# A change to a kernel

A Trainium2 kernel in Tile. Each change is traced through the code before it is run; then its result is given, and at the end why.

## The inputs

From the reference program:

~~~python
D_MODEL = 1024
BATCH = 1
SEQ = 512
DEPTH = 1
DEC_BATCH = 1
DEC_SEQ = 64
PAST_LEN = 512
CHUNK = 64
HEAD_DIM = 64
A_HEADS = 8
B_HEADS = 8
IDX_HEADS = 4
IDX_DIM = 64
TOPK_MAX = 256
ROPE_THETA = 500000.0
ROT_DIM = HEAD_DIM // 4
Q_BLOCK = 128
N_GROUPS = 4
EXPERTS_PER_GROUP = 8
N_EXPERTS = N_GROUPS * EXPERTS_PER_GROUP
TOP_K_EXPERTS = 2
D_EXPERT = 256
N_BRANCHES = 2
RMS_EPS = 1e-6
A_WIDTH = A_HEADS * HEAD_DIM
B_WIDTH = B_HEADS * HEAD_DIM
IN_WIDTH = 3 * A_WIDTH + IDX_HEADS * IDX_DIM + IDX_DIM + IDX_HEADS + 3 * B_WIDTH + N_BRANCHES * D_MODEL
kernel_name = 'hybrid_dsa_stickbreak_hmoe_stream_step'
_drawn_inputs = setup_inputs
def setup_inputs(seed: int = 0) -> dict:
    key = jax.random.key(seed)
    ks = jax.random.split(key, 26)
    def nrm(k, shape, scale=1.0):
        return jax.random.normal(k, shape, jnp.float32) * scale
    return {
        'x_prompt': nrm(ks[0], (BATCH, SEQ, D_MODEL)),
        'x_sample': nrm(ks[1], (DEC_BATCH, DEC_SEQ, D_MODEL)),
        'cache_a_k': nrm(ks[2], (DEPTH, DEC_BATCH, PAST_LEN, A_HEADS, HEAD_DIM)),
        'cache_a_v': nrm(ks[3], (DEPTH, DEC_BATCH, PAST_LEN, A_HEADS, HEAD_DIM)),
        'cache_a_kidx': nrm(ks[4], (DEPTH, DEC_BATCH, PAST_LEN, IDX_DIM)),
        'cache_b_k': nrm(ks[5], (DEPTH, DEC_BATCH, PAST_LEN, B_HEADS, HEAD_DIM)),
        'cache_b_v': nrm(ks[6], (DEPTH, DEC_BATCH, PAST_LEN, B_HEADS, HEAD_DIM)),
        'c_prompt': nrm(ks[7], (BATCH, D_MODEL)),
        'c_sample': nrm(ks[8], (DEC_BATCH, D_MODEL)),
        'w_ada': nrm(ks[9], (DEPTH, D_MODEL, 6 * D_MODEL), 0.5 * D_MODEL ** -0.5),
        'b_ada': nrm(ks[10], (DEPTH, 6 * D_MODEL), 0.02),
        'norm1_g': 1.0 + nrm(ks[11], (DEPTH, D_MODEL), 0.02),
        'w_in': nrm(ks[12], (DEPTH, D_MODEL, IN_WIDTH), D_MODEL ** -0.5),
        'qnorm_g': 1.0 + nrm(ks[13], (DEPTH, HEAD_DIM), 0.02),
        'knorm_g': 1.0 + nrm(ks[14], (DEPTH, HEAD_DIM), 0.02),
        'w_up_a': nrm(ks[15], (DEPTH, A_WIDTH, D_MODEL), A_WIDTH ** -0.5),
        'w_up_b': nrm(ks[16], (DEPTH, B_WIDTH, D_MODEL), B_WIDTH ** -0.5),
        'w_out': nrm(ks[17], (DEPTH, D_MODEL, D_MODEL), D_MODEL ** -0.5),
        'norm2_g': 1.0 + nrm(ks[18], (DEPTH, D_MODEL), 0.02),
        'w_rg': nrm(ks[19], (DEPTH, D_MODEL, N_GROUPS), D_MODEL ** -0.5),
        'b_rg': nrm(ks[20], (DEPTH, N_GROUPS), 0.01),
        'w_re': nrm(ks[21], (DEPTH, D_MODEL, N_EXPERTS), D_MODEL ** -0.5),
        'b_re': nrm(ks[22], (DEPTH, N_EXPERTS), 0.01),
        'w_e_gate': nrm(ks[23], (DEPTH, N_EXPERTS, D_MODEL, D_EXPERT), D_MODEL ** -0.5),
        'w_e_up': nrm(ks[24], (DEPTH, N_EXPERTS, D_MODEL, D_EXPERT), D_MODEL ** -0.5),
        'w_e_down': nrm(ks[25], (DEPTH, N_EXPERTS, D_EXPERT, D_MODEL), D_EXPERT ** -0.5),
    }
def setup_inputs(seed=0):
    import zlib
    import numpy as np
    out = dict(_drawn_inputs(seed))
    spreads = {}
    factors = {'cache_a_k': 2.903,
     'cache_a_kidx': 2.841,
     'cache_b_k': 8.0,
     'cache_b_v': 3.18,
     'norm1_g': 2.896,
     'qnorm_g': 8.0,
     'knorm_g': 2.926,
     'norm2_g': 5.411,
     'b_rg': 8.0,
     'b_re': 8.0}
    for name, (base, spread) in spreads.items():
        noise = np.random.default_rng([zlib.crc32(name.encode()), seed]).standard_normal(out[name].shape)
        drawn = base * np.exp(spread * noise) if base else spread * noise
        out[name] = jnp.asarray(drawn.astype(out[name].dtype))
    for name, factor in factors.items():
        out[name] = (out[name] * factor).astype(out[name].dtype)
    return out
~~~

## The kernel

This version passes the check below. Parts that the changes do not touch are left out, as marked.

~~~python
from contextlib import ExitStack
import numpy as np
import concourse.bass as bass
import concourse.tile as tile
from concourse import mybir
from concourse._compat import with_exitstack
F32 = mybir.dt.float32
F32R = mybir.dt.float32r
BF = mybir.dt.bfloat16
I32 = mybir.dt.int32
AF = mybir.ActivationFunctionType
ALU = mybir.AluOpType
# ... lines 13 to 17 left out
DEC = 64
PAST = 512
# ... lines 20 to 22 left out
KD = 8
# ... lines 24 to 40 left out
def body(ctx, tc, I, O):
# ... lines 42 to 47 left out
    work = ctx.enter_context(tc.tile_pool(name="work", bufs=2))
# ... lines 49 to 88 left out
    def ada_rows(p, pl):
        m = pl.tile([128, 512], F32, name="modrow", tag="modrow", bufs=1)
        dve.tensor_copy(m, p)
        return m
# ... lines 93 to 111 left out
    def turn_x(t):
        r = rows(t)
        for half in range(2):
            tp = tp_ps("tpx")
            for kk in range(4):
                k = half * 4 + kk
                pe.transpose(tp[:, kk * 128:kk * 128 + r], xt[t][:r, k * 128:(k + 1) * 128], ident[:r, :r])
# ... lines 119 to 123 left out
    def load_ada(q, kk):
        w = wa0[q, kk] = xp.tile([128, 2, 2, 256], F32, name="wa0", tag="raw", bufs=8)
        for i in range(2):
            sp.dma_start(w[:, i], wada[:, 2 * kk + i, 0:2048].rearrange("p (v n) -> p v n", v=2)[:, :, q * 256:(q + 1) * 256])
    ada = {}
    def ada_part(q, kk):
        if kk == 0:
            ada[q] = av_ps("ada0")
        w, p = wa0[q, kk], ada[q]
        for i in range(2):
            k = 2 * kk + i
# ... lines 135 to 156 left out
    def weight_tiles(n, pool_=None, tags=("whi", "wlo"), bufs=2, kk=KD):
        return [(pool_ or w8).tile([128, kk, n], F32R, name=nm, tag=tag, bufs=bufs)
# ... lines 159 to 163 left out
    def split_weights(src, n):
        raw = load_weights(src, n, None, next(slots_))
        hi, lo = weight_tiles(n, kk=src.shape[0] // 128)
# ... lines 167 to 202 left out
    def stacked_sum(p, n):
        u = work.tile([64, 324], F32, name="vsum", tag="vsum")
        act.copy(u[:, :n], p[64:128, :n])
        dve.tensor_add(u[:, :n], p[0:64, :n], u[:, :n])
        return u[:, :n]
    def stacked(p, n, lhs, hi, lo):
# ... lines 209 to 211 left out
        return stacked_sum(p, n)
    pending = []
    def advance():
        for g in list(pending):
            if next(g, True):
                pending.remove(g)
    def flush():
        while pending:
            advance()
# ... lines 221 to 231 left out
    def steps(g, n=99):
        for _ in range(n):
            if next(g, "end") == "end":
                return
    def project(i, handler, banks=(mm_ps, mm_ps)):
        hi, lo = wts.pop(i)
        conv = conv_proj(i + 1)
        for ti, t in enumerate(order):
# ... lines 240 to 247 left out
            if t < 4:
                pending.append(handler(t, p[:, :256]))
            else:
                pending.append(handler(t, stacked(p, 256, lambda k: hT[:, k, HS:HS + 128], hi, lo)))
            advance()
# ... lines 253 to 255 left out
    def do_rope(dst, src, t, nh, eng=dve):
        r = rows(t)
        tab = rope[:r, t, None, :]
        a = Tp.tile([128, 8, 16], F32, name="ra", tag="ra", bufs=2)
        b = Tp.tile([128, 8, 16], F32, name="rb", tag="rb", bufs=2)
        eng.tensor_tensor(a[:r, :nh], src[:, :, 0:16], tab[:, :, 0:16].to_broadcast([r, nh, 16]), op=ALU.mult)
        turned_ = src[:, :, 0:16].rearrange("p h (i c) -> p h i c", i=2)[:, :, ::-1]
        eng.tensor_tensor(b[:r, :nh].rearrange("p h (i c) -> p h i c", i=2), turned_,
                          tab[:, :, 16:32].rearrange("p o (i c) -> p o i c", i=2).to_broadcast([r, nh, 2, 8]), op=ALU.mult)
        eng.tensor_tensor(dst[:, :, 0:16], a[:r, :nh], b[:r, :nh], op=ALU.add)
    def out_rows(o, t, c0, n):
        if t < 4:
            return O[o + "_p"][t * 128:(t + 1) * 128, c0:c0 + n]
        return O[o + "_s"][:, c0:c0 + n]
    def to_T(src, t, c, dst):
        r = rows(t)
        tp = tp_ps("tpq")
        for j in range(2):
            pe.transpose(tp[:, j * 128:j * 128 + r], src[:r, j * 128:(j + 1) * 128], ident[:r, :r])
        evac(t, dst, tp[:, 0:256].rearrange("p (j c) -> p j c", j=2)[:, :, :r])
    def normed_handler(c, gi, out, dst_p, dst_s):
        def f(t, p):
            r = rows(t)
            if t % 2:
                y = work.tile([128, 4, 64], F32, name="yn", tag="yh", bufs=3)
            else:
                y = Wp.tile([128, 4, 64], F32, name="yn", tag="wb", bufs=3)
            src = p[:r].rearrange("p (h d) -> p h d", h=4)
            sq = Tp.tile([128, 4, 64], F32, name="sqh", tag="sqh", bufs=2)
            act.activation(sq[:r], src, AF.Square)
            dve.tensor_mul(y[:r], src, gq[:r, gi, None, :].to_broadcast([r, 4, 64]))
            ss = small.tile([128, 4], F32, name="ssh", tag="ssh")
            dve.reduce_sum(ss[:r], sq[:r], axis=AX.X)
            rs = rstd_of(ss[:r], 4, 1.0 / 64, "rsh")
            yield
            dve.tensor_mul(y[:r], y[:r], rs[:, :, None].to_broadcast([r, 4, 64]))
            do_rope(y[:r], y[:r], t, 4, pool)
            yf = y.rearrange("p h d -> p (h d)")
            if out:
                sp.dma_start(out_rows(out, t, c * 256, 256), yf[:r])
            yield
            if t < 4:
                to_T(yf, t, c, dst_p[:, 2 * c:2 * c + 2, t * 128:t * 128 + 128])
            else:
                to_T(yf, t, c, dst_s[:, 2 * c:2 * c + 2, 512:576])
        return f
    def plain_handler(c, out, dst_p, dst_s):
        def f(t, p):
            r = rows(t)
            y = work.tile([128, 256], F32, name="yp", tag="yh", bufs=3)
            act.copy(y[:r], p[:r])
            if out:
                sp.dma_start(out_rows(out, t, c * 256, 256), y[:r])
            yield
            if t < 4:
                to_T(y, t, c, dst_p[:, 2 * c:2 * c + 2, t * 128:t * 128 + 128])
            else:
                to_T(y, t, c, dst_s[:, 2 * c:2 * c + 2, 512:576])
        return f
    def v_handler(c, out, dst):
        def f(t, p):
            r = rows(t)
            d = dst[:r, t, c * 256:(c + 1) * 256]
            act.copy(d, p[:r])
            sp.dma_start(out_rows(out, t, c * 256, 256), d)
            yield
        return f
    def v_tile(name):
        return Vp.tile([128, KD * 324], F32, name=name, tag="v", bufs=3)[:, 0:NT * 512]
    def qkv_tiles():
        return (Tp.tile([128, 4, NTOK], F32, name="qT", tag="qT"), Tp.tile([128, 4, SEQ], F32, name="kT", tag="kT"),
                Tp.tile([128, 4, PAST + DEC], F32, name="kS", tag="kS"),
                Tp.tile([128, 4, 512], F32, name="vc", tag="vc"))
    def cache_load(src):
        raw = w8.tile([128, 4, 512], F32, name="craw", tag="wa", bufs=1)
        sp.dma_start(raw, src.rearrange("o b (c p) h d -> p (o b c) (h d)", p=128))
        return raw
    def cache_kT(raw, dst):
        for pr in range(4):
            yield
            tp = tp_ps("tpc")
            for c in range(4):
                pe.transpose(tp[:, c * 128:(c + 1) * 128], raw[:, c, pr * 128:(pr + 1) * 128], ident)
            evac(pr, dst[:, pr, 0:512], tp)
# ... lines 340 to 347 stand in the diff
        do_rope(kk[:r, 0:1], kk[:r, 0:1], t, 1)
        do_rope(q[:r], q[:r], t, 4)
        act.copy(kk[:r, 1], kk[:r, 0])
        if t < 4:
            sp.dma_start(O["aki_p"][t * 128:(t + 1) * 128, :], kk[:, 0])
        else:
            sp.dma_start(O["aki_s"], kk[:64, 0])
        yield
        yield
        tp = tp_ps("tpi")
        pe.transpose(tp[:, 0:r], kk[:r].rearrange("p h d -> p (h d)"), ident[:r, :r])
        act.copy(kiT[:, t * 128:t * 128 + 128] if t < 4 else kiS[:, 512:576], tp[:, 0:r])
        to_T(q.rearrange("p h d -> p (h d)"), t, 0, qiT[:, :, t * 128:t * 128 + r])
    def scores(t):
        r = rows(t)
        nk = (t + 1) * 128 if t < 4 else 576
        for h in range(4):
            yield
            j = h % 2
            q = qiT[64 * j:64 * j + 64, h // 2, t * 128:t * 128 + r]
            rel = Xp.tile([128, 576], F32, name="rel", tag="rel", bufs=2)
            parts = ((0, 512), (512, 576)) if t == 4 else ((0, nk),)
            for a, b in parts:
                s = s_ps("sidx")
                kk = kiT[64 * j:64 * j + 64, a:b] if t < 4 else kiS[64 * j:64 * j + 64, a:b]
                pe.matmul(s[:r, :b - a], q, kk, start=True, stop=True)
                act.activation(rel[:r, a:b], s[:r, :b - a], AF.Relu, scale=0.125)
            if h == 0:
                dve.tensor_scalar(acc[t][:r], rel[:r, :nk], wix[:r, t, 0:1], 0.0, op0=ALU.mult, op1=ALU.add)
            else:
                dve.scalar_tensor_tensor(acc[t][:r], rel[:r, :nk], wix[:r, t, h:h + 1], acc[t][:r],
                                         op0=ALU.mult, op1=ALU.add)
        if t < 4:
            dve.memset(acc[t][0:64, nk - 64:nk], SCORE_OUT)
    def choose():
        for i in range(18):
            for t in (4, 3, 2, 1):
                if i < (16 if t < 4 else 18):
                    r = rows(t)
                    m8 = small.tile([128, 8], F32, name="m8", tag="m8")
                    dve.max(m8[:r], acc[t][:r])
                    dve.match_replace(acc[t][:r], m8[:r], acc[t][:r], SCORE_TAKEN)
                    yield
        for t in (4, 3, 2, 1):
# ... lines 392 to 398 stand in the diff
            sp.dma_start(ada_w[n], wada[:, n % KD, 2048 * (n // KD + 1):2048 * (n // KD + 2)])
    def ada_filler(i, k):
        def f():
            if k == 0:
                ada_p[i] = s_ps("adas")
# ... lines 404 to 426 stand in the diff
        for c in range(n):
            pe.transpose(tp[:, c * 128:(c + 1) * 128], E[:, c * 128:(c + 1) * 128], ident)
        PT = Wp.tile([128, 640], F32, name="PT", tag="PT", bufs=3)
        act.copy(PT[:, :nk], tp[:, :nk])
        return PT
    def transposed_s(E):
        PT = Wp.tile([128, 640], F32, name="PT", tag="PT", bufs=3)
        tp = tp_ps("tpe")
        for c in range(4):
            pe.transpose(tp[:, c * 128:(c + 1) * 128], E[:, c * 128:(c + 1) * 128], ident)
        act.copy(PT[:, :512], tp)
        tp = tp_ps("tpe")
        pe.transpose(tp[:64, :128], E[:, 512:576], ident)
        act.copy(PT[:64, 512:640], tp[:64, :128])
        return PT
    def skewed(items, lags=(0, 2, 3)):
        for i in range(len(items) + lags[-1]):
            advance()
            yield i
            for g, lag in enumerate(lags):
                if 0 <= i - lag < len(items):
                    items[i - lag][g]()
    def out_bank(t):
        return (av_ps if t % 2 else mm_ps)("o")
    def mix_prompt(t, qT, kT, v, oT, probs):
        nk = (t + 1) * 128
        st = {}
        def head(c, j):
            def scores():
                s = s_ps("sa")
                pe.matmul(s[:, :nk], qT[64 * j:64 * j + 64, c, t * 128:(t + 1) * 128],
                          kT[64 * j:64 * j + 64, c, 0:nk], start=True, stop=not probs["mask"])
                if probs["mask"]:
                    pe.matmul(s[:, nk - 128:nk], identb, trib[:, 0:128], start=False, stop=True)
                st["e", c, j] = probs["f"](t, nk, [s], 0)
            def turn():
                st["pt", c, j] = transposed(st["e", c, j], nk)
            def values():
                if j == 0:
                    return
                if c == 0:
                    st["o"] = out_bank(t)
                o = st["o"]
                for kc in range(t + 1):
                    for i in range(2):
                        pe.matmul(o[64 * i:64 * i + 64, c * 128:(c + 1) * 128],
                                  v[:, kc, (2 * c + i) * 64:(2 * c + i + 1) * 64],
                                  st["pt", c, i][:, kc * 128:(kc + 1) * 128], start=(kc == 0), stop=(kc == t))
                if c == 3:
                    dve.tensor_copy(oT[:, :, t * 128:(t + 1) * 128], o.rearrange("p (c q) -> p c q", c=4))
            return scores, turn, values
        return [head(c, j) for c in range(4) for j in range(2)]
    def mix_sample(qT, kS, vc, v, oT, probs):
        st = {}
        def first():
            s2 = s_ps("s2")
            for c in range(4):
                for j in range(2):
                    pe.matmul(s2[64 * j:64 * j + 64, c * 64:(c + 1) * 64], qT[64 * j:64 * j + 64, c, 512:576],
                              kS[64 * j:64 * j + 64, c, 512:576], start=True, stop=not probs["mask"])
                if probs["mask"]:
                    pe.matmul(s2[:, c * 64:(c + 1) * 64], identb, trib[:, 128:192], start=False, stop=True)
            st["pre"] = probs["pre"](s2)
        def pair(c):
            def scores():
                if c == 0:
                    first()
                s = s_ps("ss")
                for j in range(2):
                    pe.matmul(s[64 * j:64 * j + 64, :], qT[64 * j:64 * j + 64, c, 512:576],
                              kS[64 * j:64 * j + 64, c, 0:512], start=True, stop=True)
                st["e", c] = probs["f"](4, 576, [s, st["pre"]], c)
            def turn():
                st["pt", c] = transposed_s(st["e", c])
            def values():
                if c == 0:
                    st["o"] = out_bank(4)
                o, PT = st["o"], st["pt", c]
                for kc in range(5):
                    w = 128 if kc < 4 else 64
                    for j in range(2):
                        h = 2 * c + j
                        lhs = vc[:, kc, h * 64:(h + 1) * 64] if kc < 4 else v[0:64, 4, h * 64:(h + 1) * 64]
                        pe.matmul(o[64 * j:64 * j + 64, c * 64:(c + 1) * 64], lhs,
                                  PT[:w, kc * 128 + 64 * j:kc * 128 + 64 * j + 64], start=(kc == 0), stop=(kc == 4))
                if c == 3:
                    dve.tensor_copy(oT[:, :, 512:576], o[:, 0:256].rearrange("p (c q) -> p c q", c=4))
            return scores, turn, values
        return [pair(c) for c in range(4)]
    def softmax_pre(s2):
        x2 = Wp.tile([128, 2, 256], F32, name="x2", tag="pre", bufs=1)
        dve.tensor_copy(x2[:, 0], s2[:, 0:256])
        return x2
    def softmax_probs(t, nk, s, c):
        X = Wp.tile([128, 577], F32, name="X", tag="wa", bufs=3)
        mn = small.tile([128, 2], F32, name="mn", tag="mn")
        n0 = min(nk, 512)
        dve.tensor_tensor_reduce(X[:, :n0], s[0][:, :n0], sel[t][:, :n0], op0=ALU.add, op1=ALU.min,
                                 scale=-0.125, scalar=3.0e38, accum_out=mn[:, 0:1])
        m = mn[:, 0:1]
        if t == 4:
            dve.tensor_tensor_reduce(X[:, 512:576], s[1][:, 0, c * 64:(c + 1) * 64], sel[t][:, 512:576], op0=ALU.add,
                                     op1=ALU.min, scale=-0.125, scalar=mn[:, 0:1], accum_out=mn[:, 1:2])
            m = mn[:, 1:2]
        sm = small.tile([128, 2], F32, name="sm", tag="sm")
        act.activation(X[:, :nk], X[:, :nk], AF.Exp, bias=m, scale=-1.0, accum_out=sm[:, 0:1])
        dve.reciprocal(sm[:, 1:2], sm[:, 0:1])
        dve.tensor_scalar(X[:, :nk], X[:, :nk], sm[:, 1:2], None, op0=ALU.mult)
        return X
    def stick_pre(s2):
        kb = Wp.tile([128, 2, 256], F32, name="kbp", tag="pre", bufs=1)
        act.activation(kb[:, 0], s2[:, 0:256], AF.Sigmoid, scale=-0.125)
        act.activation(kb[:, 1], s2[:, 0:256], AF.Sigmoid, scale=0.125)
        return kb
    def stick_probs(t, nk, s, c):
        K = Wp.tile([128, 577], F32, name="K", tag="wa", bufs=3)
        B = Wp.tile([128, 576], F32, name="B", tag="wb", bufs=3)
        n0 = min(nk, 512)
        act.activation(K[:, :n0], s[0][:, :n0], AF.Sigmoid, scale=-0.125)
        act.activation(B[:, :n0], s[0][:, :n0], AF.Sigmoid, scale=0.125)
        if t == 4:
            pool.tensor_copy(K[:, 512:576], s[1][:, 0, c * 64:(c + 1) * 64])
            pool.tensor_copy(B[:, 512:576], s[1][:, 1, c * 64:(c + 1) * 64])
        pool.memset(K[:, nk:nk + 1], 1.0)
        dve.tensor_tensor_scan(K[:, nk - 1::-1], K[:, nk - 1::-1], zero1.to_broadcast([128, nk]), initial=1.0,
                               op0=ALU.mult, op1=ALU.add)
        dve.tensor_mul(B[:, :nk], B[:, :nk], K[:, 1:nk + 1])
        return B
    pa = {"mask": False, "f": softmax_probs, "pre": softmax_pre}
    pb = {"mask": True, "f": stick_probs, "pre": stick_pre}
    def o_tile(name):
        return v_tile(name)[:, 0:4 * NTOK].rearrange("p (c q) -> p c q", c=4)
    outs = []
    def mixers():
        nonlocal Tp, Xp, Wp, qiT, kiT, kiS
        T_cm, Tp = open_pool(name="Tp", bufs=1)
        qbT, kbT, kbS, vcb = qkv_tiles()
        for t in range(1, 5):
            nk = (t + 1) * 128 if t < 4 else 576
            sel[t] = Tp.tile([128, nk], BF, name=f"sel{t}")
            acc[t] = Tp.tile([128, nk], F32, name=f"acc{t}")
        X_cm, Xp = open_pool(name="Xp", bufs=1)
        qiT = Xp.tile([128, 2, NTOK], F32, name="qiT")
        kiT = Xp.tile([128, SEQ], F32, name="kiT")
        kiS = Xp.tile([128, PAST + DEC], F32, name="kiS")
        act.copy(kiS[:, 0:512], tpk)
# ... lines 573 to 586 stand in the diff
                    next(caches, None)
        steps(caches)
        steps(ranked)
        X_cm.__exit__(None, None, None)
        W_cm, Wp = open_pool(name="Wp", bufs=2)
        ada_load(0)
        fillers.extend(ada_filler(i, k) for i in range(2) for k in range(KD))
        chosen = choose()
        vb = v_tile("vb").rearrange("p (t c) -> p t c", t=NT)
        for i in range(2, 6):
            h = v_handler(i - 2, "bv", vb) if i < 4 else plain_handler(i - 4, None, qbT, qbT)
            for _ in project(i, h):
                steps(chosen, CH[0])
        obT = o_tile("obT")
        va = v_tile("va").rearrange("p (t c) -> p t c", t=NT)
        items = mix_sample(qbT, kbS, vcb, vb, obT, pb)
        for t in range(3, -1, -1):
            items += mix_prompt(t, qbT, kbT, vb, obT, pb)
        values = (g for i in range(6, 8) for g in project(i, v_handler(i - 6, "av", va)))
        for i in skewed(items, LAGB):
            if i % 4 == 3:
                next(values, None)
            steps(chosen, CH[1])
        steps(values)
        steps(chosen)
        qaT, kaT, kaS, vca = qkv_tiles()
        sp.dma_start(vca, I["cache_a_v"].rearrange("o b (c p) h d -> p (o b c) (h d)", p=128))
        for i in range(8, 12):
            h = normed_handler(i - 8, 1, "ak", kaT, kaS) if i < 10 else normed_handler(i - 10, 0, None, qaT, qaT)
            for n, _ in enumerate(project(i, h, (mm_ps, s_ps))):
                if i == 10 and n == 4:
                    kar = cache_load(I["cache_a_k"])
        oaT = o_tile("oaT")
        steps(cache_kT(kar, kaS))
        items = []
        items += mix_prompt(3, qaT, kaT, va, oaT, pa)
        items += mix_sample(qaT, kaS, vca, va, oaT, pa)
        for t in range(3):
            items += mix_prompt(t, qaT, kaT, va, oaT, pa)
        steps(skewed(items, LAGA))
        conv_ = conv_proj(13)
        steps(conv_)
        W_cm.__exit__(None, None, None)
        T_cm.__exit__(None, None, None)
        outs.extend((obT, oaT))
    Tp = Xp = Wp = qiT = kiT = kiS = None
    FILL = (1, 4)
    CH, LAGB, LAGA = (2, 1), (0, 2, 3), (0, 2, 3)
    with tc.manual_schedule(engines=ENG):
        load_x(0)
        sp.dma_start(ident, I["c_ident"])
        load_x(1)
        sp.dma_start(csil[0:8], I["c_prompt"].rearrange("o (k p) -> (o k) p", p=128))
        sp.dma_start(csil[8:16], I["c_sample"].rearrange("o (k p) -> (o k) p", p=128))
        load_x(2)
        sp.dma_start(prow[0:48], I["b_ada"].rearrange("o (k p) -> (o k) p", p=128))
        sp.dma_start(prow[48:56], I["norm1_g"].rearrange("o (k p) -> (o k) p", p=128))
        sp.dma_start(prow[56:64], I["norm2_g"].rearrange("o (k p) -> (o k) p", p=128))
        load_x(3)
        load_ada(0, 0)
        load_ada(0, 1)
        load_x(4)
        load_ada(0, 2)
        load_ada(0, 3)
        hi, lo = wqk = weight_tiles(324, Vp, ("v", "v", "v"), 3)
        raw = Vp.tile([128, KD, 324], F32, name="raw", tag="v", bufs=3)
        wsrc = I["w_in"][0][:, CQI:CQI + 324].rearrange("(k p) n -> p k n", p=128)
        sp.dma_start(raw[:, 0:4], wsrc[:, 0:4])
        for kk in range(4):
            load_ada(1, kk)
        sp.dma_start(raw[:, 4:8], wsrc[:, 4:8])
        square_x(0)
        scale_x(0)
        square_x(1)
        scale_x(1)
        act.activation(csil, csil, AF.Silu)
        turn_x(0)
        square_x(2)
        tpc = tp_ps("tpc")
        pe.transpose(tpc[:, 0:16], csil, ident[0:16, 0:16])
# ... lines 667 to 680 left out
        for kk in range(2):
            ada_part(0, kk)
        turn_x(4)
        for kk in range(2, 4):
            ada_part(0, kk)
        ada_last(0)
        for q in range(2, 4):
            for kk in range(4):
                load_ada(q, kk)
# ... lines 690 to 699 left out
        for q in range(4):
# ... lines 701 to 707 left out
            for i in range(-1, 10 if q < 3 else 5):
# ... lines 709 to 711 left out
                if q < 3 and i == G0[q]:
                    for kk in range(4):
                        ada_part(q + 1, kk)
# ... lines 715 to 747 left out
    for pc in range(4):
        sg = {}
        for nm, g0 in (("a", 0), ("b", 1024)):
            ghi, glo = gw.pop(0) if gw else split_weights(w_in[:, CG + g0 + pc * 256:CG + g0 + pc * 256 + 256], 256)
            for _ in range(2 if pc == 0 else 1):
# ... lines 753 to 792 left out
    def load_out(pc):
        raw = w8.tile([128, KD, 256], F32, name="raw", tag=("raw", "wa")[pc % 2], bufs=1)
        sp.dma_start(raw, w_out[:, pc * 256:(pc + 1) * 256].rearrange("(k p) n -> p k n", p=128))
        raw_out.append(raw)
    def split_out():
# ... lines 798 to 800 left out
        wo.append((hi, lo))
# ... lines 802 to 822 left out
    trif = work.tile([128, 128], F32, name="trif", tag="yh", bufs=3)
# ... lines 824 to 843 left out
    modr = work.tile([32, 128], F32, name="modr", tag="vsum")
# ... lines 845 to 859 left out
    def router_shift():
# ... lines 861 to 864 left out
        crow = work.tile([2, 36], F32, name="crow", tag="vsum")
# ... lines 866 to 881 left out
    def out_add(t, pc, u):
        r = rows(t)
        cs = slice(pc * 256, (pc + 1) * 256)
        tm = work.tile([128, 256], F32, name="tm", tag="yh", bufs=3)
# ... lines 886 to 949 left out
    def halves(t, cut):
# ... lines 951 to 954 left out
        for eng, a, b in ((dve, 0, cut), (pool, cut, D)):
# ... lines 956 to 958 left out
            parts.append((eng, ps_, hv))
# ... lines 960 to 1091 left out
    def ring_tile(k, n, name):
        parts, tag = ring[turnstile[0] % len(ring)]
        turnstile[0] += 1
        if parts == 2:
            return [E1.tile([128, k // 2, n], F32, name=name, tag=tag, bufs=5 if tag == "wy" else 4) for _ in range(2)]
        w = (w8 if parts else E2).tile([128, k, n], F32, name=name, tag=tag, bufs=2 if tag in ("whi", "wlo") else 1)
        return [w[:, a * k // 2:(a + 1) * k // 2] for a in range(2)]
    def expert_tiles(e, tags=None):
        out, todo = [], []
        for i, (nm, src, k, n) in enumerate((("g", wg_, KD, FE), ("u", wu_, KD, FE), ("d", wd_, 2, D))):
# ... lines 1102 to 1108 left out
            out.append(w)
            for a in range(2):
                todo.append((nm, a, w[a], src[:, a * k // 2:(a + 1) * k // 2]))
        return out, todo
    def load(todo):
        for _, _, w, src in todo:
# ... lines 1115 to 1143 left out
    def gathered_T(base, n, oh=None):
        xTs = [Ep.tile([128, KD, 128], F32, name="xT", tag="xT", bufs=3) for _ in range((n + 127) // 128)]
# ... lines 1146 to 1166 left out
    def expert_parts(xT, c0, w, wp, ws, out, gw=None):
# ... lines 1168 to 1175 left out
        sl = work.tile([128, FE], F32, name="sl", tag="yh", bufs=3)
# ... lines 1177 to 1183 left out
        aT = work.tile([128, 2, CAP], F32, name="aT", tag="vsum")
# ... lines 1185 to 1194 left out
        out.append(ye)
# ... lines 1196 to 1201 left out
    def put_rows(ye, idx_ap, e=None):
# ... lines 1203 to 1209 left out
        puts.append(st)
# ... lines 1211 to 1213 left out
    with tc.manual_schedule(engines=ENG):
# ... lines 1215 to 1237 left out
        chain, slot, both = iter(()), iter(()), ((dve, 0, 640), (pool, 640, D))
# ... lines 1239 to 1321 left out
        chain4, slot, weights = choose(4), slots(3), choice_weights()
# ... lines 1323 to 1325 left out
        for _ in range(9):
# ... lines 1327 to 1344 left out
        xTs = [Ep.tile([128, KD, 128], F32, name="xT", tag="xT", bufs=3) for _ in range(2)]
# ... lines 1346 to 1456 left out
def kernel(**inputs):
# ... lines 1458 to 1460 left out
    arrays, I, O = {}, {}, {}
# ... lines 1462 to 1465 left out
        I[n] = nc.dram_tensor("in_" + n, a.shape, mybir.dt.from_np(a.dtype), kind="ExternalInput").ap()
# ... lines 1467 to 1473 left out
    return (y[None, :SEQ], y[None, SEQ:NTOK]) + tuple(r.results[0]["out_" + n] for n, _ in _OUTS[1:])
~~~

## The check

Each version is built for the chip and then run in the instruction-level simulator with its race detector on. The run must end, and the outputs must be finite and agree with the reference within bounds. A version can fail by a data race, a semaphore race, a deadlock, NaN or inf, wrong values, a read of memory that it has not written, or a refusal by the build. The simulator fills memory that was never written with NaN and refuses most reads of bytes that still belong to an earlier tile. Tile gives a tile its slot at its first write; tiles of one tag take their slots in the order in which the code first writes them, while other ready work may be reordered; a deadlock over slots is found when the kernel is built.

## Change 1, to the kernel above

~~~diff
--- before.py
+++ after.py
@@ -340,8 +340,8 @@
     sel, acc = {0: sel0}, {}
     def qk_handler(t, p):
         r = rows(t)
-        q = work.tile([128, 4, 64], F32, name="qk", tag="yh", bufs=3)
-        kk = Tp.tile([128, 2, 64], F32, name="kk", tag="kk", bufs=2)
+        q = Xp.tile([128, 4, 64], F32, name="qk", tag="qk", bufs=5)
+        kk = Xp.tile([128, 2, 64], F32, name="kk", tag="kk", bufs=5)
         act.copy(q[:r], p[:r, 0:256].rearrange("p (h d) -> p h d", h=4))
         act.copy(kk[:r, 0:1], p[:r, None, 256:320])
         act.copy(wix[:r, t, :], p[:r, 320:324])
@@ -392,7 +392,7 @@
             r = rows(t)
             for j in range(1 if t < 4 else 2):
                 dve.tensor_scalar(sel[t][64 * j:64 * j + r], acc[t][:r], -2.0e38, NEG, op0=ALU.is_gt, op1=ALU.mult)
-    ada_p, ada_w = {}, {}
+    ada_p, ada_w, ada_b = {}, {}, {}
     def ada_load(n):
         if n < 2 * KD:
             ada_w[n] = w8.tile([128, 2048], F32, name="wa", tag="wa", bufs=1)
@@ -404,23 +404,29 @@
             ada_step(ada_p[i], ada_w.pop(KD * i + k), k)
             ada_load(KD * i + k + 1)
             if k == KD - 1:
-                ada_finish(i, ada_p[i])
+                pending.append(ada_finish(i, ada_p[i]))
+            if k == KD - 3:
+                ada_bias(i)
         return f
-    def ada_finish(i, p):
-        m = ada_rows(p, Wp)
-        br = Wp.tile([128, 512], F32, name="brow", tag="brow", bufs=1)
+    def ada_bias(i):
+        br = ada_b[i] = Wp.tile([128, 512], F32, name="brow", tag="brow", bufs=1)
         for j in range(4):
             sp.dma_start(br[32 * j:32 * j + 32, :],
                          I["b_ada"][:, 2048 * (i + 1) + 512 * j:2048 * (i + 1) + 512 * (j + 1)].to_broadcast([32, 512]))
-        dve.tensor_add(m, m, br)
+    def ada_finish(i, p):
+        m = ada_rows(p, Wp)
+        dve.tensor_add(m, m, ada_b[i])
         if i == 1:
             g2row = Wp.tile([64, 512], F32, name="g2row", tag="brow", bufs=1)
             for j in range(2):
                 sp.dma_start(g2row[32 * j:32 * j + 32, :],
                              I["norm2_g"][:, 512 * j:512 * (j + 1)].to_broadcast([32, 512]))
+            for _ in range(3):
+                yield
             dve.scalar_tensor_tensor(m[0:64], m[0:64], 1.0, g2row, op0=ALU.add, op1=ALU.mult)
         for g in range(2):
             sp.dma_start(mod_d[g, 2 * i:2 * i + 2, :].rearrange("v (b n) -> (v b) n", b=2), m[16 * g::32, :])
+        yield
     def transposed(E, nk):
         tp = tp_ps("tpe")
         n = nk // 128
@@ -573,14 +579,17 @@
         kbr = cache_load(I["cache_b_k"])
         load_proj(1)
         sp.dma_start(vcb, I["cache_b_v"].rearrange("o b (c p) h d -> p (o b c) (h d)", p=128))
+        turns = []
         for t in order:
             p = first_rows[t][:, :324]
             index_part(t, *wqk, (7, KD))
-            pending.append(qk_handler(t, p if t < 4 else stacked_sum(p, 324)))
-            advance()
+            turns.append(qk_handler(t, p if t < 4 else stacked_sum(p, 324)))
+            steps(turns[-1], 2)
         caches, ranked = cache_kT(kbr, kbS), (g for t in (4, 1, 2, 3) for g in scores(t))
         for i in range(2):
             for n, _ in enumerate(project(i, plain_handler(i, "bk", kbT, kbS))):
+                if i == 0:
+                    steps(turns[n])
                 for _ in range(((0, 0, 3, 3, 3), (3, 3, 3, 3, 3))[i][n]):
                     next(ranked, None)
                 if i == 0 and n < 4:
~~~

### Trace

1. The hunks, in order.
 - Hunk 1: `q` moves from `work` tag "yh" (3 slots) to `Xp` tag "qk" (5 slots). `kk` moves from `Tp` tag "kk" (2 slots) to `Xp` tag "kk" (5 slots). Shapes are unchanged.
 - Hunk 2: adds the dict `ada_b`.
 - Hunk 3: the `b_ada` DMAs move to `ada_bias(i)`, run at k = KD-3 = 5. `ada_finish` becomes a generator in `pending`, with three yields before the `g2row` use when i is 1. Buffers: `Wp` tags "modrow" and "brow" (1 slot each), PSUM tile `ada_p[i]`, DRAM `mod_d`.
 - Hunk 4: index handlers go into `turns`, take two steps in the loop over `order`, and finish at trip n of `project(0, ...)`.

2. Is `Xp` open when `qk_handler` first allocates? `X_cm, Xp = open_pool(name="Xp", bufs=1)` precedes the `for t in order` loop, and `nonlocal ... Xp` rebinds the name that the handler sees. The generator body runs only on `steps(turns[-1], 2)`, so `Xp` is not None there. Closed by those lines.

3. Slots for "qk" and "kk". The five turns allocate five of each tag, one per t. No sixth tile exists, so no slot is waited for. All five `q` and `kk` stay live from the `order` loop into project 0. With the old 3 and 2 slots, the new schedule would have left the fourth `q` waiting for a transpose that comes later in the code. Five removes that cycle.

4. Space. Per partition, `q` is 4*64*4 = 1024 bytes, times 5 = 5120. `kk` is 2*64*4 = 512, times 5 = 2560.
 - `Xp` already held `qiT` 4608, `kiT` 2048, `kiS` 2304 and `rel` 2*2304 = 4608, in all 13568. The new total is 21248.
 - `Wp` opens after `X_cm.__exit__` while `Tp` is still open. It holds "wa" 3*2308, "wb" 3*2304, "PT" 3*2560, "pre" 2048, "modrow" 2048 and "brow" 2048, about 27660.
 - `Xp` stays below what already fits there later, and `Tp` loses 1024. Whether some other pool is open only during `Xp` stands in unprinted lines; nothing printed shows one.

5. How far does a turn get in two steps? The first `next` does the copies, ropes and output DMA, up to the first `yield`. The second goes from the first to the second `yield`, doing nothing. Reads of the PSUM rows `p` and of `stacked_sum`'s "vsum" tile all lie in the first step, as before, so the two "vsum" slots and the `first_rows` banks are released no later than before.

6. Does every turn finish before `Xp` closes? `steps(turns[n])` runs to exhaustion for each n of project 0. The table `((0, 0, 3, 3, 3), (3, 3, 3, 3, 3))[i][n]` has five entries, and `if i == 10 and n == 4` uses a fifth trip, so n runs 0 to 4 and all five finish. `X_cm.__exit__` comes after both projects and after `steps(ranked)`. No leftover handler uses `Xp`.

7. Do the scores read `kiT`, `kiS` or `qiT` before the turns write them? `scores` yields at the start of each head.
 - Calls at n = 2: call 1 pauses, call 2 does t=4 head 0, call 3 does head 1. These need `qiT` of t=4 and `kiS[:, 512:576]`.
 - Calls at n = 3: t=4 head 2, head 3 (then pausing in t=1), and t=1 head 0, which needs `kiT[:, 0:256]` from t = 0 and 1.
 - Calls at n = 4: t=1 heads 1 to 3.
 - In project 1, t = 2 and 3 follow, with all turns done.
 
 So t=4 must be at index 2 or less of `order`, and t = 0 and 1 at index 3 or less. The definition of `order` is left out.

8. What do the printed lines say of `order`? The code writes `for t in order` where `range(NT)` would give the natural sequence, and `ranked` begins with 4, which suits a sequence with 4 early. Against this, the old code finished the last turn at n = 1, just before the first score at n = 2, so the old timing allowed any order. With 4 at index 4, the n = 2 matmul would read unwritten `kiS` columns. This stays open as the main risk; no printed line shows that bad order.

9. Engine order in hunk 4. The tail of a turn is a transpose to "tpi", `act.copy`, then `to_T`. Each wait is on work earlier in the code: `kk` written by the ropes and `act.copy(kk[:r, 1], kk[:r, 0])`, `q` by the copies and rope. Tile derives those semaphores from the accesses. The output DMA and the PE both only read `kk`. The transposes write PSUM and ScalarE (in `to_T` for an odd t VectorE) reads it, as the Trainium skill's PSUM page allows. No cycle follows.

10. `ada_bias` and the single "brow" slot. br0 is written at filler (0,5) and read by `dve.tensor_add(m, m, ada_b[i])` on the first advance after filler (0,7). br1 is written at (1,5), six fillers after (0,7). Could no advance fall between? The filler calls are in left-out lines, but `project` calls `advance()` once per tile, so unless six fillers ran in one tile there is an advance inside six fillers. br1's DMA then waits only on an earlier add. If fillers run more densely, the slot would block, but the printed lines do not show that.

11. `g2row` shares "brow". It is allocated after the add of br1 in the same generator step, so that slot's last reader precedes it in code. `m` stays live over the three yields in "modrow", and m1 takes that slot only after m0's `mod_d` DMAs, issued in `ada_finish(0)`'s first step. All three values exist at the `scalar_tensor_tensor`: `m`, `g2row` rows 0 to 63, and the constant 1.0. Its SBUF inputs are full tiles or slices from partition 0, so they share a start quadrant.

12. PSUM `ada_p[i]` is now held until the next advance rather than released at once. A filler (1,0) in between would want a second `s_ps` slot. The projections in that stretch use `(mm_ps, mm_ps)`, so the other scores slot is free of them. The slot count of `s_ps` is not printed, but the mixers pipeline with it, and the first tile is released on an advance within the same project tile or the next.

13. Does `ada_finish(1)` complete before `mod_d` is read and `Wp` closes? It needs four advances to reach its DMAs. `skewed` advances once per item, and projects 8 to 11 add twenty more. The later readers of the modulation rows come after the mixers. The DMA sources are in `Wp` tiles, written before `W_cm.__exit__`. Closed by `advance()` in `skewed`.

14. Weighing. Slots, space, pool lifetimes and the moved bias DMAs close. Riskiest is the t=4 score at n = 2 reading `kiS[:, 512:576]`, closed by `steps(turns[n])` provided `order` puts 4 early, as `ranked` starting with 4 suggests. Next is the "brow" reuse, closed by the add on the intervening advance. No certain fault is found; the forecast is a pass.

Verdict before the run: it passes the check (chance of passing: 77 in 100).

### Result

The version passed the check.

## Why change 1 passed

A near version deadlocked:

~~~text
DeadlockException: Deadlock detected!
Tile qk_749 (needed by I-751, InstTensorCopy from kernel.py::345) is waiting for a slot of tag 'yh' of pool 'work' (bufs=3); all of that tag's slots are held by qk_689, qk_709, qk_729.
If the tiles on a line above must be live at the same time, raise bufs= for their tag or give some of them another tag.
  line 1479, in kernel: with tile.TileContext(nc) as tc:
~~~

From that version to this one:

~~~diff
--- before.py
+++ after.py
@@ -341,6 +341,6 @@
     def qk_handler(t, p):
         r = rows(t)
-        q = work.tile([128, 4, 64], F32, name="qk", tag="yh", bufs=3)
-        kk = Tp.tile([128, 2, 64], F32, name="kk", tag="kk", bufs=5)
+        q = Xp.tile([128, 4, 64], F32, name="qk", tag="qk", bufs=5)
+        kk = Xp.tile([128, 2, 64], F32, name="kk", tag="kk", bufs=5)
         act.copy(q[:r], p[:r, 0:256].rearrange("p (h d) -> p h d", h=4))
         act.copy(kk[:r, 0:1], p[:r, None, 256:320])
~~~

The place most likely to break is the life of each `q`. `steps(turns[-1], 2)` stops a turn at its second `yield`, while `to_T`, the last reader of `q`, runs only from `steps(turns[n])` inside project 0. All five `q` and all five `kk` are therefore first written before any turn has read its own for the last time. `tag="qk", bufs=5` and `tag="kk", bufs=5` give every one a slot.

The near version already had five `kk` slots but kept `q` on `work` tag 'yh' with 3. The message names three holders, qk_689, qk_709 and qk_729, and a fourth tile, qk_749, whose first write I-751 waits. The readers that would free a slot come later in the code, behind that write; which instructions close the cycle beyond this is not named. Likely, the waiting `act.copy` holds up ScalarE work that the second turn's transposes need.

The rule, from the message and the stated slot order: a tag needs as many slots as it has tiles that must be live at the same time, because the last reads that would free a slot wait for work behind the waiting write. Before the change, `pending.append(...)` with `advance()` in each trip finished earlier turns while later ones began, so 3 and 2 slots sufficed.

On a chip. No chip run of this version is shown, and a pass in the simulator leaves that open.

The trace in hindsight. Step 3 decided it: the five live `q` have five slots here, and the near version's three close a cycle.

Two steps contain false words. Step 3, "With the old 3 and 2 slots, the new schedule would have left the fourth `q` waiting": with 2 `kk` slots the third `kk` would wait first; the fourth `q` is right only once `kk` has at least 3 slots; the near version gives it 5. Step 13, "`skewed` advances once per item": the loop has `len(items) + lags[-1]` trips, 39 for the 36 items with `LAGB`.

Step 8's guess at `order` and steps 10 and 12, on filler density and score banks, rest on left-out lines. The pass settles, for this build and simulator run, that the scores found written keys, and that "brow" and the held `ada_p` bank did not deadlock.

To carry over. When generator steps are moved so that handlers stop before their last read and finish in a later loop, count the tiles of each tag live at the split and compare that with `bufs`, each tag separately.
